# A change to a kernel

A Trainium2 kernel in raw Bass. Each change is traced through the code before it is run; then its result is given, and at the end why.

## The inputs

From the reference program:

~~~python
D_MODEL = 1024
BATCH = 1
SEQ = 1024
DEPTH = 1
DEC_BATCH = 1
DEC_SEQ = 64
PAST_LEN = 512
CHUNK = 64
D_MIX = D_MODEL
D_CONV = D_MIX // 4
D_ATT = D_MIX // 2
D_SC = D_MIX - D_CONV - D_ATT
N_HEADS_B = 8
HEAD_DIM_B = D_ATT // N_HEADS_B
CONV_A_WIDTH = 31
CONV_C_WIDTH = 3
BAND_CHUNKS = 8
BAND_PAST = BAND_CHUNKS * CHUNK
REL_CLIP = 128
N_REL = 2 * REL_CLIP + 1
N_MEM = 256
N_HEADS_X = 4
HEAD_DIM_X = D_MODEL // N_HEADS_X
D_FF = 4 * D_MODEL
EPS = 1e-6
NEG = -1e30
IN_COLS = 2 * D_CONV + 3 * D_ATT + 3 * D_SC
SPLITS = (D_CONV, 2 * D_CONV, 2 * D_CONV + D_ATT, 2 * D_CONV + 2 * D_ATT, 2 * D_CONV + 3 * D_ATT,
          2 * D_CONV + 3 * D_ATT + D_SC, 2 * D_CONV + 3 * D_ATT + 2 * D_SC)
kernel_name = 'hybrid_streaming_encoder_step'
~~~

The reference program's inputs, by name, type and shape:

~~~text
x_prompt: float32 [1, 1024, 1024]
x_sample: float32 [1, 64, 1024]
cache_conv_a: float32 [1, 1, 30, 256]
cache_band_k: float32 [1, 1, 512, 8, 64]
cache_band_v: float32 [1, 1, 512, 8, 64]
cache_conv_c: float32 [1, 1, 2, 256]
cache_mem_k: float32 [1, 1, 256, 4, 256]
cache_mem_v: float32 [1, 1, 256, 4, 256]
mem_prompt: float32 [1, 256, 1024]
norm_mix: float32 [1, 1024]
w_in: float32 [1, 1024, 2816]
conv_a_w: float32 [1, 31, 256]
conv_a_b: float32 [1, 256]
ln_a_g: float32 [1, 256]
ln_a_b: float32 [1, 256]
q_norm: float32 [1, 64]
k_norm: float32 [1, 64]
rel_bias: float32 [1, 8, 257]
conv_c_w: float32 [1, 3, 256]
out_norm: float32 [1, 1024]
w_out: float32 [1, 1024, 1024]
norm_x: float32 [1, 1024]
norm_mem: float32 [1, 1024]
w_xq: float32 [1, 1024, 1024]
w_xk: float32 [1, 1024, 1024]
w_xv: float32 [1, 1024, 1024]
xq_norm: float32 [1, 256]
xk_norm: float32 [1, 256]
w_xo: float32 [1, 1024, 1024]
norm_ff: float32 [1, 1024]
w_up: float32 [1, 1024, 4096]
w_down: float32 [1, 4096, 1024]
~~~

## The kernel

This version passes the check below. Parts that the changes do not touch are left out, as marked.

~~~python
from contextlib import ExitStack
import numpy as np
import concourse.bass as bass
from concourse import mybir
F32 = mybir.dt.float32
F32R = mybir.dt.float32r
ACT = mybir.ActivationFunctionType
ALU = mybir.AluOpType
AX = mybir.AxisListType
P = 128
D = 1024
KT = D // P
SEQ, DEC = 1024, 64
NCH = 3
CH = 364
T = NCH * CH
TOK = SEQ + DEC
NMEM = 256
# ... lines 19 to 22 left out
BLK = [128 * b for b in range(8)] + [T - 128]
BC = [(0, 384, (0, 1, 2)), (384, 768, (3, 4, 5)), (768, T, (6, 7, 8))]
_cols = {}
# ... lines 26 to 29 left out
    _cols[_name] = _n
    _n += _w
NPAR = _n
S_MEM, S_IN, S_OUT, S_XQ, S_XO, S_UP = 0, 16, 38, 46, 54, 62
# ... lines 34 to 53 left out
        self.tile_read = sem("tile_read")
        self.stat_done = sem("stat_done")
        self.stat_read = sem("stat_read")
        self.rc_done = sem("rc_done")
        self.bc_done = sem("bc_done")
        self.bc_used = sem("bc_used")
# ... lines 60 to 86 left out
        self.xa_nrm = sem("xa_nrm")
        self.ya_sig = sem("ya_sig")
        self.ya_done = sem("ya_done")
        self.gn_done = sem("gn_done")
# ... lines 91 to 100 left out
        self.cq_rc = sem("cq_rc")
        self.gq_ready = sem("gq_ready")
        self.rx_ready = sem("rx_ready")
# ... lines 104 to 118 left out
        self.pt_lo = sem("pt_lo")
        self.pv_done = sem("pv_done")
        self.o_used = sem("o_used")
# ... lines 122 to 125 left out
        self.b_lo = sem("b_lo")
# ... lines 127 to 133 left out
        self.xkv_lo = sem("xkv_lo")
# ... lines 135 to 159 left out
def build(nc, xT, memT, slabs, par, rbrev, ctxa, ctxc, kcT, vc, mkcT, mvc,
          o_y, o_ca, o_cc, o_k, o_v, o_kc, o_vc, o_mk, o_mv):
    ctx = ExitStack()
    with ctx:
        base = (nc.sbuf_base + 31) // 32 * 32
        TB = 4 * T
        A0, B0, Y0, W0 = base, base + 16 * TB, base + 32 * TB, base + 40 * TB
        R0 = W0 + 3 * 8192
        def at(name, shape, dt, off):
            return nc.alloc_sbuf_tensor_at(name, shape, dt, offset=off, align_bytes=16)
# ... lines 170 to 172 left out
        B = [at("B_hi", [P, KT * T], F32R, B0), at("B_lo", [P, KT * T], F32R, B0 + 8 * TB)]
# ... lines 174 to 181 left out
        ID = at("ident", [P, P], F32, c0)
        ONE = at("ones", [P, 2], F32, c0 + 512)
        SEL = at("half_sel", [P, 2], F32, c0 + 544)
        PAR = at("params", [P, NPAR], F32, c0 + 576)
# ... lines 186 to 189 left out
        CKC = at("ck_rstd", [P, 8], F32, c1 + 160)
        CQR = at("cq_root", [P, 8, 9, 2], F32, c1 + 192)
        CQC = at("cq_rstd", [P, 8, 9, 2], F32, c1 + 192 + 576)
        EPSC = at("eps", [P, 1], F32, c1 + 192 + 1152)
        GQ = at("gq_scaled", [P, 3], F32, c1 + 192 + 1184)
# ... lines 195 to 200 left out
        MSQ = at("mem_sq", [P, 8, NMEM], F32, B0 + 24576)
        KV = at("mem_kv", [P, 16, NMEM], F32, B0 + 32768)
        VMN = at("mem_v", [P, 2, D], F32, B0 + 49152)
        MSUM = at("mem_sum", [P, NMEM], F32, B0 + 57344)
        RM = at("mem_rstd", [P, NMEM], F32, B0 + 60416)
        RAWM = at("w_raw_mem", [P, 2, D], F32, B0 + 61440)
        def slot(name, i, dt=F32):
            return at(name, [P, T], dt, B0 + i * TB)
        UEW = CA + SEQ + CA + DEC
        UE = at("ua_ext", [P, 2, UEW], F32, B0)
        CAW = UEW - CA
# ... lines 212 to 218 stand in the diff
            o = A0 + 8 * r * TB
            AT.append(BandOperands(
                Q=[at(f"q_hi{r}", [P, T], F32R, o), at(f"q_lo{r}", [P, T], F32R, o + TB)],
                K=[at(f"k_hi{r}", [P, T], F32R, o + 2 * TB), at(f"k_lo{r}", [P, T], F32R, o + 3 * TB)],
# ... lines 223 to 227 left out
        SS = [at(f"scores{r}", [P, 2, 640], F32, B0 + 5120 * r) for r in range(2)]
        BIAS = [at("bias0", [P, 2, 640], F32, B0 + 10240), at("bias1", [P, 2, 640], F32, W0 + 18432)]
        PT = [[at(f"pt_{n}{r}", [P, 4, 256], F32R, W0 + 4096 * (2 * r + x)) for x, n in enumerate(("hi", "lo"))]
              for r in range(2)]
# ... lines 232 to 237 stand in the diff
        ext_d = nc.dram_tensor("bias_ext_d", [8, 768], F32, kind="Internal").ap()
# ... lines 239 to 242 left out
        W2 = [at("w_hi_b", [P, 2, D], F32R, A0 + 2 * TB + 8192), at("w_lo_b", [P, 2, D], F32R, A0 + 2 * TB + 16384)]
        XSQ = [at(f"xq_sq{i}", [P, T], F32, B0 + (6 + i) * TB) for i in range(2)]
        CX, XR = [], []
        for h, (q0, kv0) in enumerate(((B0 + 2 * TB, B0 + 10 * TB), (A0 + 8 * TB, A0 + 12 * TB), (A0, A0 + 4 * TB))):
            CX.append(CrossOperands(
                Q=[at(f"xq_hi{h}", [P, 2 * T], F32R, q0), at(f"xq_lo{h}", [P, 2 * T], F32R, q0 + 2 * TB)],
                KV=[at(f"xkv_hi{h}", [P, 4, 512], F32R, kv0), at(f"xkv_lo{h}", [P, 4, 512], F32R, kv0 + 8192)]))
            XR.append(at(f"xkv_raw{h}", [P, 4, 512], F32, kv0 + 8192))
        CX, XR = CX + CX[1:2], XR + XR[1:2]
        XPT = [at("xpt_hi", [P, 2, 512], F32R, W0 + 8192), at("xpt_lo", [P, 2, 512], F32R, W0 + 8192 + 4096)]
        XS = at("x_scores", [P, 2, 2, NMEM], F32, W0 + 16384)
        HID = TT
        def y(i):
            return Y[:, i * T:(i + 1) * T]
        Y4, Y5 = y(4), y(5)
        PS = ctx.enter_context(nc.psum_tensor("ps", [P, 8, 512], F32))
# ... lines 259 to 263 left out
        def par_col(name, i=0):
            return PAR[:, _cols[name] + i:_cols[name] + i + 1]
        def ps_tile(par):
            return PS[:, 3 * par:3 * par + 3, 0:CH]
        def chunks(ap):
# ... lines 269 to 287 left out
        def dve_split2(e, sl, par):
            e.wait_ge(s.w_hi, sl + 1)
            e.tensor_tensor(W2[1][:, par], RAW2[:, par], W2[0][:, par].bitcast(F32), ALU.subtract).then_inc(s.w_lo, 1)
        def cache_lo(e, j):
            r = AT[j % 2]
            for n, (dst, src) in enumerate(((r.KC, RKC[:, :]), (r.VC, RVC[:, :, :]))):
                e.wait_ge(s.kc_hi, 2 * j + n + 1)
                full = (slice(None),) * len(dst[0].shape)
                e.tensor_tensor(dst[1][full], src, dst[0][full].bitcast(F32), ALU.subtract).then_inc(s.kc_lo, 1)
# ... lines 297 to 311 left out
        def pe_part(e, par, wpar, X, ks, W=None, k0=0, woff=0, first=True, last=True, kwait=None):
            wh, wl = W or (WH, WL)
            for n, k in enumerate(ks):
                if kwait is not None:
                    kwait(k)
                w = slice(woff + k * P, woff + (k + 1) * P)
                for m, (wt, xt) in enumerate(((wh, X[0]), (wh, X[1]), (wl, X[0]))):
                    for c in range(NCH):
                        col = (k0 + k) * T + c * CH
                        ins = e.matmul(PS[:, 3 * par + c, 0:CH], wt[:, wpar, w], xt[:, col:col + CH],
                                       start=(first and n == 0 and m == 0), stop=(last and n == len(ks) - 1 and m == 2))
            if last:
                ins.then_inc(s.tile_done, 1)
# ... lines 325 to 332 left out
            def used(self, n):
                return n - self.other
        def pe_stat(e, cnt, pairs, rhs, bc_seen):
            if cnt.stat:
                e.wait_ge(s.stat_read, cnt.stat)
            if bc_seen:
                e.wait_ge(s.bc_used, bc_seen)
            for b, t0 in enumerate(BLK):
                for n, src in enumerate(pairs):
                    ins = e.matmul(PS[:, 6, 2 * b:2 * b + 2], src[:, t0:t0 + P], rhs[:, :],
                                   start=(n == 0), stop=(n == len(pairs) - 1))
            ins.then_inc(s.stat_done, 1)
            cnt.stat += 1
        def pe_bcast(e, cnt, src, first_wait=None, chunks=(0, 1, 2)):
            def used(n):
                e.wait_ge(s.bc_used, cnt.used(n))
            if first_wait is not None:
                first_wait()
            for c in chunks:
                lo, hi, blocks = BC[c]
                n = cnt.bc
                if c == 0:
                    used(n)
                if c == 1:
                    e.wait_ge(s.stat_read, cnt.stat)
                if c == 2:
                    used(n - 1)
                bank = 6 if c == 1 else 7
                for b in blocks:
                    ins = e.transpose(PS[:, bank, BLK[b] - lo:BLK[b] - lo + P], src(b), ID[:, :])
                ins.then_inc(s.bc_done, 1)
                cnt.bc += 1
        def act_bcast(e, cnt, dst):
            for c, (lo, hi, blocks) in enumerate(BC):
                bank = 6 if c == 1 else 7
                e.wait_ge(s.bc_done, cnt.bc + 1)
                e.activation(dst[:, lo:hi], PS[:, bank, 0:hi - lo], ACT.Copy).then_inc(s.bc_used, 1)
                cnt.bc += 1
        def act_root(e, cnt, dim):
            e.wait_ge(s.stat_done, cnt.stat + 1)
            if cnt.rc:
                e.wait_ge(s.rc_done, cnt.rc)
            e.activation(CRT[:, :], PS[:, 6, 0:18:2], ACT.Sqrt, bias=EPSC[:, :], scale=1.0 / dim)\
                .then_inc(s.stat_read, 1)
            cnt.stat += 1
            cnt.rc += 1
# ... lines 379 to 393 left out
        CUM = [0]
# ... lines 395 to 409 left out
        def xexps(u):
# ... lines 411 to 418 stand in the diff
            return g * 8 + (S_UP + (8 if not isinstance(g, int) or g < N_G - 1 else 4))
# ... lines 420 to 423 left out
        K_AC, K_O = (6, 7, 0, 1), (2, 3, 4, 5)
# ... lines 425 to 427 left out
        def _(sp):
# ... lines 429 to 479 left out
        def _(g):
# ... lines 481 to 525 left out
                g.dma_start(o_cc[1, i], y(i)[:, T - CC:T]).then_inc(s.state_out, 16)
            def load_bias(j):
# ... lines 528 to 534 stand in the diff
                    g.wait_ge(s.bias_in, 16 * j)
                g.dma_start(BIAS[j % 2][:, :, :], bass.AP(rep_d.tensor, 2 * j * 768 + 127,
# ... lines 537 to 540 left out
                g.memset(BIAS[j % 2][0:64, :, 576:640], BIG).then_inc(s.bias_ready, 1)
                g.wait_ge(s.bias_ready, 2 * j + 1)
# ... lines 543 to 549 stand in the diff
                g.dma_start(RKC[:, :], kcT[j]).then_inc(s.cache_in, 16)
                g.dma_start(RVC[:, :, :], vc[:, :, j * P:(j + 1) * P].rearrange("a p n -> p a n")).then_inc(s.cache_in, 16)
            g.wait_ge(s.tile_read, S_IN + 22)
# ... lines 553 to 596 left out
        def _(e):
# ... lines 598 to 651 left out
            for n in range(4):
                e.wait_ge(s.mv_tr, n + 1)
                e.activation(VMN[:, n // 2, (n % 2) * 512:(n % 2) * 512 + 512], PS[:, 6 + n % 2, :], ACT.Copy)\
# ... lines 655 to 658 left out
            def group_sq(n, tiles, ready, cnt_ready):
                e.wait_ge(ready, cnt_ready)
# ... lines 661 to 666 stand in the diff
                    group_sq(0, (y(6), y(7)), s.yc_done, 4)
                if i == 11:
                    act_root(e, cnt, 256)
                if i == 12:
                    act_bcast(e, cnt, BCC)
                if 11 <= i <= 18:
                    j = i - 11
                    e.wait_ge(s.tile_read, S_IN + 10 + j + 1)
                    e.wait_ge(s.stat_done, cnt.stat)
                    e.activation(TT[:, :], QKV[j][:, :], ACT.Square).then_inc(s.qk_sq, 1)
                    e.wait_ge(s.stat_done, cnt.stat + 1)
# ... lines 678 to 680 left out
                if i == 19:
                    e.wait_ge(s.stat_done, cnt.stat + 1)
                    e.activation(CRT[:, :], PS[:, 6, 0:18:2], ACT.Copy, scale=1.0 / 256).then_inc(s.stat_read, 1)
                    cnt.stat += 1
                    act_bcast(e, cnt, BCM)
                    group_sq(1, (y(0), y(1)), s.xa_sub, 2)
                if i == 20:
                    act_root(e, cnt, 256)
                    act_bcast(e, cnt, BCV)
                    for h in range(2):
                        e.wait_ge(s.xa_nrm, h + 1)
# ... lines 692 to 703 stand in the diff
                if j >= 2:
                    e.wait_ge(s.pv_done, 9 * (j - 1))
                e.activation(r.KC[0][:, :], RKC[:, :], ACT.Copy).then_inc(s.kc_hi, 1)
                e.activation(r.VC[0][:, :, :], RVC[:, :, :], ACT.Copy).then_inc(s.kc_hi, 1)
            def q_hi(j):
                e.wait_ge(s.q_nrm, 3 * j + 3)
                e.activation(AT[j % 2].Q[0][:, :], QKV[j][:, :], ACT.Copy).then_inc(s.qk2_hi, 1)
            def k_hi(j):
                e.wait_ge(s.k_nrm, 3 * j + 3)
                e.activation(AT[j % 2].K[0][:, :], QKV[4 + j][:, :], ACT.Copy).then_inc(s.qk2_hi, 1)
            def v_hi(j, c):
                r = AT[j % 2]
                e.wait_ge(s.bc_done, N_ACT_BC + 9 * j + 7 + c)
                bank = 6 if c == 1 else 7
                nb = 3 if c < 2 else 2
                e.activation(r.V[0][:, 3 * c:3 * c + nb], PS[:, bank, 0:nb * P].rearrange("p (b n) -> p b n", n=P),
                             ACT.Copy).then_inc(s.v_hi, 1)
                if c == 2:
                    e.activation(r.V[0][0:64, 8], PS[0:64, bank, 256:384], ACT.Copy).then_inc(s.v_hi, 1)
            def prepare(j, i):
                if i == 0:
                    rstd_heads(j, 0)
# ... lines 726 to 732 stand in the diff
                for x in CHUNKS.get(i, ()):
                    if x >= 6:
                        v_hi(j, x - 6)
            def exps(n):
                _, cols, _ = keys(n)
# ... lines 738 to 751 left out
            def pt_hi(n):
                for p in range(pieces(n)):
                    rows, w = piece(n, p)
                    e.wait_ge(s.t_done, CUM[n] + p + 1)
                    if n >= 2:
                        e.wait_ge(s.pv_done, n - 1)
                        e.wait_ge(s.pt_lo, CUM[n - 1])
                    e.activation(pt_piece(0, n, p), PS[0:rows, 4 + p, 0:w], ACT.Copy).then_inc(s.pt_hi, 1)
            def o_square(i):
                e.wait_ge(s.pad_ready, 9)
                e.wait_ge(s.o_used, 18 * (i + 1))
                if i >= 2:
                    e.wait_ge(s.o_sum, i - 1)
                e.activation(OS[min(i, 1)][:, :], y(2 + i), ACT.Square).then_inc(s.o_sq, 1)
# ... lines 766 to 777 stand in the diff
                pt_hi(n)
                if n + 1 < N_U:
                    exps(n + 1)
                if n:
                    o_out(n - 1)
                if n < 27:
                    prepare(n // 9 + 1, n % 9)
                if n == 28:
                    o_square(0)
# ... lines 787 to 793 left out
                if n in (32, 33):
                    act_split2(e, S_OUT + n - 32, n - 32)
# ... lines 796 to 867 left out
            def xpt_hi(q):
# ... lines 869 to 875 left out
                e.activation(XPT[0][:, :, 0:w], PS[:, k:k + 2, 0:w], ACT.Copy).then_inc(s.x_pthi, 1)
            def xo_hi(q):
                h, g = divmod(q, 3)
                e.wait_ge(s.x_pv, q + 1)
                for d in range(2):
                    lo, c, w = (512 * g, 0, 512) if g < 2 else (SEQ, 64, 64)
                    col = (2 * h + d) * T + lo
                    e.activation(B[0][:, col:col + w], PS[:, 6 + d, c:c + w], ACT.Copy).then_inc(s.x_ohi, 1)
            act_root(e, cnt, 256)
            done = None
            for u in range(N_XU):
                q, last = xgroup(u)
                if last:
                    xpt_hi(q)
                if u + 2 < N_XU:
                    xexp(u + 2)
                if done is not None:
                    xo_hi(done)
                done = q if last else None
                for h, part in X_SPLIT.get(u, ()):
                    x_hi_part(h, part)
                if u in (17, 18):
                    act_split2(e, S_XO + u - 17, u - 17)
# ... lines 899 to 901 left out
            for par in range(2):
                act_split(e, S_XO + 2 + par, par, S_XO)
# ... lines 904 to 931 left out
        def _(e):
# ... lines 933 to 1051 left out
            def conv_c(i, gate, h3, out):
                for j in range(3):
                    w = par_col("conv_c_w", 2 * j + i)
                    src = y(i)[:, j:j + T - CC]
                    if j == 0:
# ... lines 1057 to 1059 left out
                        e.tensor_scalar(gate[:, 0:T - CC], src, w, None, ALU.mult).then_inc(s.c3_done, 1)
                    else:
                        e.wait_ge(s.c3_done, 3 * i + j)
                        e.scalar_tensor_tensor(gate[:, 0:T - CC], src, w, gate[:, 0:T - CC], ALU.mult, ALU.add)\
                            .then_inc(s.c3_done, 1)
            def group_sum(n):
                e.wait_ge(s.g_sq, 2 * n + 2)
# ... lines 1067 to 1072 stand in the diff
                    evac(i, y(4) if c == 0 else y(2))
                elif i in (5, 8):
# ... lines 1075 to 1077 left out
                    e.wait_ge(s.tile_read, S_IN + i + 1)
                    e.tensor_tensor(y(c)[:, CC:CC + SEQ], a[:, 0:SEQ], b[:, 0:SEQ], ALU.mult).then_inc(s.uc_done, 1)
                    e.tensor_tensor(y(c)[:, 2 * CC + SEQ:T], a[:, SEQ:TOK], b[:, SEQ:TOK], ALU.mult)\
# ... lines 1081 to 1105 left out
                        e.scalar_tensor_tensor(y(6 + c), y(6 + c), par_col("out_norm", 6 + c), BCC[:, :],
                                               ALU.mult, ALU.mult).then_inc(s.gn_done, 1)
# ... lines 1108 to 1117 left out
                if i == 20:
                    dve_recip(e, cnt)
                    cnt.bc += 3
                    for h in range(2):
                        e.wait_ge(s.bc_used, cnt.bc)
                        e.wait_ge(s.xa_sub, 2)
                        e.scalar_tensor_tensor(y(h), y(h), par_col("ln_a_g", h), BCV[:, :], ALU.mult, ALU.mult)\
                            .then_inc(s.xa_nrm, 1)
                    for h in range(2):
                        e.wait_ge(s.ya_sig, h + 1)
                        e.scalar_tensor_tensor(y(h), y(h), par_col("ln_a_b", h), SGM[h][:, :], ALU.add, ALU.mult)\
                            .then_inc(s.ya_done, 1)
# ... lines 1130 to 1141 stand in the diff
                e.scalar_tensor_tensor(dst[:, lo:hi], dst[:, lo:hi], gain, PS[:, 6 if c == 1 else 7, 0:hi - lo],
                                       ALU.mult, ALU.mult).then_inc(done, 1)
# ... lines 1144 to 1153 left out
            def prepare(j, i):
                for x in CHUNKS.get(i, ()):
                    if x < 3:
                        heads_nrm(QKV[j], GQ[:, 0:1], s.q_nrm, x)
                    elif x < 6:
                        heads_nrm(QKV[4 + j], par_col("k_norm"), s.k_nrm, x - 3)
                    else:
                        v_lo(j, x - 6)
                    cnt.bc += 1
                if j == 0:
                    if i == 2:
                        cache_lo(e, j)
                    if i in (4, 6):
                        qk_lo(e, j, (i - 4) // 2)
            def biased(n):
                _, cols, off = keys(n)
# ... lines 1170 to 1172 left out
                if n >= 2:
                    e.wait_ge(s.t_done, CUM[n - 1])
# ... lines 1175 to 1180 left out
            def normalise(n):
                _, cols, _ = keys(n)
# ... lines 1183 to 1186 left out
                e.reciprocal(REC[:, m:m + 2], SUM[:, m:m + 2]).then_inc(s.rec_done, 1)
                e.wait_ge(s.rec_done, n + 1)
                for h in range(2):
                    e.tensor_scalar(SS[n % 2][:, h, 0:cols], SS[n % 2][:, h, 0:cols], REC[:, m + h:m + h + 1], None,
                                    ALU.mult).then_inc(s.p_ready, 1)
            def pt_lo(n):
                for p in range(pieces(n)):
                    rows, w = piece(n, p)
# ... lines 1195 to 1206 stand in the diff
                e.memset(y(i)[:, TOK:T], 0.0).then_inc(s.pad_ready, 1)
            e.wait_ge(s.gq_ready, 2)
# ... lines 1209 to 1212 left out
            def b_lo(n, k):
                e.wait_ge(s.b_hi, n + 1)
                sl = slice(k * T, (k + 1) * T)
                e.tensor_tensor(B[1][:, sl], y(k), B[0][:, sl].bitcast(F32), ALU.subtract).then_inc(s.b_lo, 1)
# ... lines 1217 to 1224 stand in the diff
                if n + 1 < N_U:
                    biased(n + 1)
                pt_lo(n)
                if n + 1 < N_U:
# ... lines 1229 to 1234 stand in the diff
                    b_lo(0, 6)
                if n == 31:
                    b_lo(1, 7)
                if n == 32:
                    o_add(2)
                if n in (33, 34):
                    dve_split2(e, S_OUT + n - 33, n - 33)
# ... lines 1242 to 1250 stand in the diff
                if i < 3:
                    o_norm(i + 1)
                e.wait_ge(s.o_nrm, i + 1)
                b_lo(4 + i, 2 + i)
            for par in range(2):
                dve_split(e, S_OUT + 2 + par, par)
            e.wait_ge(s.o_nrm, 4)
            e.memset(ACC[:, :], 0.0).then_inc(s.acc_zero, 1)
            def residual(t0, i, par, norm, src_in, acc0, src0=0):
# ... lines 1260 to 1285 left out
            def xq_nrm(h, chunks):
                e.wait_ge(s.xs_sq, 2 * h + 2)
                for c in chunks:
                    lo, hi, _ = BC[c]
# ... lines 1290 to 1292 left out
                    for k in range(2):
                        ins = e.scalar_tensor_tensor(y(2 * h + k)[:, lo:hi], y(2 * h + k)[:, lo:hi],
# ... lines 1295 to 1347 left out
            def xo_lo(q):
                h, g = divmod(q, 3)
                for d in range(2):
                    lo, c, w = (512 * g, 0, 512) if g < 2 else (SEQ, 64, 64)
# ... lines 1352 to 1357 left out
            for u in range(N_XU):
# ... lines 1359 to 1362 left out
                q, last = xgroup(u)
# ... lines 1364 to 1367 left out
                done = q if last else None
# ... lines 1369 to 1371 left out
                if u == 8:
                    for X in B:
                        e.wait_ge(s.stat_done, N_STAT_X + 4)
                        e.wait_ge(s.xs_sum, 4)
                        e.wait_ge(s.x_pv, 3)
                        e.memset(X[:, :].bitcast(F32).rearrange("p (k t) -> p k t", t=T)[:, :, TOK:T], 0.0)\
                            .then_inc(s.o_pad, 1)
                if u in (17, 18):
                    dve_split2(e, S_XO + u - 17, u - 17)
            xo_lo(done)
            for par in range(2):
                dve_split(e, S_XO + 2 + par, par)
            e.wait_ge(s.tile_read, S_XO)
            e.memset(ACC[:, :], 0.0).then_inc(s.acc_zero, 1)
            e.wait_ge(s.acc_zero, 2)
            for par in range(2):
                residual(S_XO, 0, par, "norm_ff", s.y1_in, 16)
            with e.Fori(1, 4) as i:
                for par in range(2):
                    residual(S_XO, i, par, "norm_ff", s.y1_in, 16)
                    dve_split(e, i * 2 + (S_XO + 2 + par), par)
# ... lines 1393 to 1434 left out
        def _(e):
            cnt = Count()
            e.wait_ge(s.const_ready, 6)
            def mem_tile(par, first=False):
                for k in range(KT):
                    if first:
                        e.wait_ge(s.mem_lo, k + 1)
                    for m, (wt, xt) in enumerate(((WH, MX[0]), (WH, MX[1]), (WL, MX[0]))):
                        ins = e.matmul(PS[:, 3 * par, 0:NMEM], wt[:, par, k * P:(k + 1) * P],
# ... lines 1444 to 1449 left out
            for b in range(2):
                ins = e.matmul(PS[:, 6, 2 * b:2 * b + 2], MSUM[:, b * P:(b + 1) * P], ONE[:, :], start=True, stop=True)
# ... lines 1452 to 1469 left out
            def rc_wait(n):
                return lambda: e.wait_ge(s.rc_done, n)
            def crc(b):
# ... lines 1473 to 1479 left out
            for h in range(4):
                for b in range(2):
                    c = 2 * (2 * h + b)
                    for k in range(2):
                        ins = e.matmul(PS[:, 6, c:c + 2], MSQ[:, 2 * h + k, b * P:(b + 1) * P], ONE[:, :],
# ... lines 1485 to 1490 left out
            for h in range(4):
                for b in range(2):
                    c = 2 * h + b
                    ins = e.transpose(PS[:, 6 + h // 2, (c % 4) * P:(c % 4 + 1) * P],
# ... lines 1495 to 1498 left out
            for n in range(4):
# ... lines 1500 to 1503 left out
                for f in range(4):
                    ins = e.transpose(PS[:, 6 + n % 2, f * P:(f + 1) * P],
                                      KV[:, 8 + 4 * (n % 2) + f, (n // 2) * P:(n // 2 + 1) * P], ID[:, :])
                ins.then_inc(s.mv_tr, 1)
            n_rc = 1
            for i in range(3, 22):
# ... lines 1510 to 1522 left out
                if i == 19:
                    e.wait_ge(s.conv_step, 64)
                    pe_stat(e, cnt, (y(0), y(1)), ONE, cnt.bc)
                    st = cnt.stat
                    pe_bcast(e, cnt, lambda b: CRT[:, b:b + 1].to_broadcast([P, P]), lambda: e.wait_ge(s.stat_read, st))
                if i == 20:
                    e.wait_ge(s.g_sum, 2)
                    pe_stat(e, cnt, (TT[:, :],), ONE, cnt.bc)
                    n_rc += 1
                    pe_bcast(e, cnt, crc, rc_wait(n_rc))
                if i == 21:
# ... lines 1534 to 1540 stand in the diff
                if which < 2:
# ... lines 1542 to 1548 stand in the diff
                        w = P if b < 8 else 64
                        ins = e.transpose(PS[0:w, 6 if c == 1 else 7, (b % 3) * P:(b % 3 + 1) * P],
                                          QKV[8 + j][:, b * P:b * P + w], ID[:, :])
                ins.then_inc(s.bc_done, 1)
                cnt.bc += 1
            def scores(n):
                j, b = divmod(n, 9)
                r = AT[j % 2]
                tiles, cols, _ = keys(n)
                if b == 0:
                    e.wait_ge(s.qk2_lo, 2 * j + 2)
                    e.wait_ge(s.kc_lo, 2 * j + 2)
                if n:
                    e.wait_ge(s.ttr_done, 2 * n)
                q0 = P * b if b < 8 else TOK - P
                if b < 8:
# ... lines 1565 to 1568 left out
                for K, k0, w, bank in parts:
                    for m, (qx, kx) in enumerate(((0, 0), (1, 0), (0, 1))):
                        for h in range(2):
                            rows = slice(64 * h, 64 * h + 64)
                            ins = e.matmul(PS[:, 2 * h + bank, 0:w], r.Q[qx][rows, q0:q0 + P], K[kx][rows, k0:k0 + w],
                                           start=(m == 0), stop=(m == 2))
                ins.then_inc(s.s_done, 1)
            def transposes(n):
                tiles, cols, _ = keys(n)
# ... lines 1578 to 1580 left out
                for kt in range(tiles):
# ... lines 1582 to 1584 left out
                    for h in range(2):
                        ins = e.transpose(PS[0:w, 4 + kt // 2, (kt % 2) * 256 + h * P:(kt % 2) * 256 + h * P + P],
# ... lines 1587 to 1589 left out
            def values(n):
                j, b = divmod(n, 9)
                r = AT[j % 2]
                tiles, cols, _ = keys(n)
# ... lines 1594 to 1597 left out
                for kt in range(tiles):
# ... lines 1599 to 1601 left out
                    for m, (vx, px) in enumerate(((0, 0), (0, 1), (1, 0))):
# ... lines 1603 to 1607 left out
                        ins = e.matmul(PS[:, 7, 0:256], lhs, rhs,
                                       start=(kt == 0 and m == 0), stop=(kt == tiles - 1 and m == 2))
                ins.then_inc(s.pv_done, 1)
            def used(n):
                k = n - N_ACT_BC
                if k <= 0:
                    e.wait_ge(s.bc_used, n)
                    return
                j, k = divmod(k, 9)
                if k == 0:
                    j, k = j - 1, 9
                if k <= 3:
                    e.wait_ge(s.q_nrm, 3 * j + k)
                elif k <= 6:
                    e.wait_ge(s.k_nrm, 3 * j + k - 3)
# ... lines 1623 to 1635 stand in the diff
                    values(n - 1)
                if n + 2 < N_U:
                    scores(n + 2)
                for x in CHUNKS.get(n % 9, ()) if n < 27 else ():
                    if x % 3 == 1:
                        e.wait_ge(s.pt_lo, CUM[n + 1])
# ... lines 1642 to 1662 stand in the diff
                    e.wait_ge(s.tile_read, i * 2 + (S_OUT + par - 1))
                    pe_tile(e, par, par, B)
            def xq_tile(i):
                e.wait_ge(s.w_lo, S_XQ + i + 1)
                e.wait_ge(s.tile_read, S_XQ + i - 1)
# ... lines 1668 to 1674 stand in the diff
            assert cnt.stat == N_STAT_X, cnt.stat
            n_rc += 1
            pe_bcast(e, cnt, crc, rc_wait(n_rc))
            xq_tile(1)
            for h in range(3):
                xq_tile(2 * h + 2)
                if h:
                    pe_bcast(e, cnt, crc, chunks=(2,))
                xq_stat(h)
                xq_tile(2 * h + 3)
                n_rc += 1
                pe_bcast(e, cnt, crc, rc_wait(n_rc), chunks=(0, 1))
            def xscores(u):
                h, p = divmod(u, 5)
                r = CX[h]
                kk = 0 if p < 4 else 2
                if p == 0:
                    e.wait_ge(s.xq_lo, 2 * h + 2)
                    e.wait_ge(s.xkv_lo, 2 * h + 2)
                if u >= 2:
                    e.wait_ge(s.x_exp, xexps(u - 1))
                for b in range(xblocks(u)):
                    q0 = P * (2 * p + b) if p < 4 else TOK - P
                    for n, (k, qx, kx) in enumerate((k, qx, kx) for k in range(2) for qx, kx in ((0, 0), (1, 0), (0, 1))):
                        ins = e.matmul(PS[:, u % 2, b * NMEM:(b + 1) * NMEM], r.Q[qx][:, k * T + q0:k * T + q0 + P],
                                       r.KV[kx][:, kk, k * NMEM:(k + 1) * NMEM], start=(n == 0), stop=(n == 5))
                ins.then_inc(s.x_s, 1)
            def xtransposes(u):
                q, _ = xgroup(u)
# ... lines 1704 to 1706 left out
                for b in range(xblocks(u)):
                    c = (u % 5 % 2) * 2 + b if u % 5 < 4 else 0
                    for k in range(2):
                        ins = e.transpose(PS[:, 2 + 2 * (q % 2) + k, c * P:(c + 1) * P],
                                          XS[:, u % 2, b, k * P:(k + 1) * P], ID[:, :])
                ins.then_inc(s.x_t, 1)
            def xvalues(q):
# ... lines 1714 to 1720 left out
                if q < 2:
                    e.wait_ge(s.bc_used, cnt.used(cnt.bc))
                    e.wait_ge(s.stat_read, cnt.stat)
                for d in range(2):
                    for n, (k, vx, px) in enumerate((k, vx, px) for k in range(2) for vx, px in ((0, 0), (0, 1), (1, 0))):
                        v0 = k * NMEM + d * P
                        ins = e.matmul(PS[:, 6 + d, 0:w], r.KV[vx][:, vv, v0:v0 + P], XPT[px][:, k, 0:w],
                                       start=(n == 0), stop=(n == 5))
                ins.then_inc(s.x_pv, 1)
            e.wait_ge(s.tile_read, S_XO - 1)
            xscores(0)
            xscores(1)
            e.wait_ge(s.tile_read, S_XO)
            pe_bcast(e, cnt, crc, chunks=(2,))
            xq_stat(3)
            done = None
            for u in range(N_XU):
                xtransposes(u)
                if u + 2 < N_XU:
                    xscores(u + 2)
                if done is not None:
                    xvalues(done)
                if u == 3:
                    e.wait_ge(s.x_olo, 2)
                    n_rc += 1
                    pe_bcast(e, cnt, crc, rc_wait(n_rc))
                q, last = xgroup(u)
                done = q if last else None
# ... lines 1749 to 1848 left out
~~~

## The check

Each version is built for the chip and then run in the instruction-level simulator with its race detector on. The run must end, and the outputs must be finite and agree with the reference within bounds. A version can fail by a data race, a semaphore race, a deadlock, NaN or inf, wrong values, a read of memory that it has not written, or a refusal by the build. The simulator fills memory that was never written with NaN and refuses most reads of bytes that still belong to an earlier tile.

## Change 1, to the kernel above

~~~diff
--- before.py
+++ after.py
@@ -212,7 +212,7 @@
         CAV = at("conv_acc", [P, 2, CAW], F32, B0 + 9216)
         QKV = [slot(f"q_raw{j}", 12 + j) for j in range(4)] + [slot(f"k_raw{j}", 8 + j) for j in range(4)] \
             + [slot(f"v_raw{j}", 7 - j) for j in range(4)]
-        BCC, BCM, BCV, BCN = slot("bc_c", 6), slot("bc_mean", 4), slot("bc_var", 0), slot("bc_a", 1)
+        BCC, BCM, BCV = slot("bc_c", 6), slot("bc_mean", 4), slot("bc_var", 0)
         SGM = [slot("sig0", 2), slot("sig1", 3)]
         AT = []
         for r in range(2):
@@ -232,6 +232,7 @@
         PT5 = [[at("pt5_hi0", [P, 256], F32R, W0 + 16384), at("pt5_lo0", [P, 256], F32R, W0 + 17408)],
                [at("pt5_hi1", [P, 256], F32R, W0 + 23552), at("pt5_lo1", [P, 256], F32R, B0 + 15360)]]
         RX = at("rstd_heads", [P, 9, 2, 64], F32, R0)
+        RX0 = at("rstd_heads_q0", [P, 9, 2, 64], F32, B0 + 4128)
         RKC = at("kc_raw", [P, 512], F32, R0 + 4608)
         RVC = at("vc_raw", [P, 4, P], F32, R0 + 6656)
         BX = at("bias_ext", [8, 768], F32, B0 + 5 * TB)
@@ -411,8 +412,8 @@
             return 9 * (u // 5) + 2 * (u % 5)
         def xgroup(u):
             return 3 * (u // 5) + (u % 5) // 2, u % 5 in (1, 3, 4)
-        X_SPLIT = {0: ((1, 0), (1, 1)), 1: ((1, 2),), 2: ((1, 3),), 5: ((2, 0), (2, 1)), 6: ((2, 2),), 7: ((2, 3),),
-                   10: ((3, 0),), 11: ((3, 1), (3, 2)), 12: ((3, 3),)}
+        X_SPLIT = {0: ((1, 0), (1, 1), (1, 2)), 1: ((1, 3),), 3: ((2, 0),), 4: ((2, 1),), 5: ((2, 2),), 6: ((2, 3),),
+                   10: ((3, 0), (3, 1)), 11: ((3, 2),), 12: ((3, 3),)}
         def su(g):
             return g * 8 + (S_UP + 4)
         def sd(g):
@@ -528,7 +529,7 @@
                 if j >= 2:
                     g.wait_ge(s.ttr_done, 18 * (j - 1))
                 else:
-                    g.wait_ge(s.gn_done, 4)
+                    g.wait_ge(s.ya_done, 2)
                     g.wait_ge(s.w_lo, S_OUT)
                     g.wait_ge(s.tile_done, S_OUT)
                 if j >= 1:
@@ -543,7 +544,6 @@
                 g.memset(BIAS[j % 2][64:128, :, 0:64], BIG).then_inc(s.bias_ready, 1)
             def load_cache(j):
                 if j == 0:
-                    g.wait_ge(s.gn_done, 4)
                     g.wait_ge(s.stat_done, 14)
                 else:
                     g.wait_ge(s.kc_lo, 2 * j)
@@ -661,6 +661,18 @@
                 e.wait_ge(s.stat_done, cnt.stat)
                 e.activation(TT[:, :], tiles[0], ACT.Square).then_inc(s.g_sq, 1)
                 e.activation(Y4, tiles[1], ACT.Square).then_inc(s.g_sq, 1)
+            def rstd_heads(j, which):
+                if j == 0 and which == 0:
+                    e.wait_ge(s.cq_rc, 1)
+                    e.wait_ge(s.xa_nrm, 2)
+                elif j == 0:
+                    e.wait_ge(s.stat_done, 14)
+                    e.wait_ge(s.tile_read, S_OUT)
+                else:
+                    e.wait_ge(s.bc_done, N_ACT_BC + 9 * j + 3 * which)
+                e.activation((RX0 if j == which == 0 else RX)[:, :, :, :],
+                             CQC[:, j + 4 * which].unsqueeze(3).to_broadcast([P, 9, 2, 64]), ACT.Copy)\
+                    .then_inc(s.rx_ready, 1)
             for i in range(4, 22):
                 win_split(i)
                 if i == 10:
@@ -692,12 +704,8 @@
                         e.activation(SGM[h][:, :], y(h), ACT.Sigmoid, bias=par_col("ln_a_b", h)).then_inc(s.ya_sig, 1)
                     group_sq(2, (y(0), y(1)), s.ya_done, 2)
                 if i == 21:
+                    rstd_heads(0, 0)
                     act_root(e, cnt, 256)
-                    act_bcast(e, cnt, BCN)
-            def rstd_heads(j, which):
-                e.wait_ge(s.bc_done, N_ACT_BC + 9 * j + 3 * which)
-                e.activation(RX[:, :, :, :], CQC[:, j + 4 * which].unsqueeze(3).to_broadcast([P, 9, 2, 64]), ACT.Copy)\
-                    .then_inc(s.rx_ready, 1)
             def cache_hi(j):
                 r = AT[j % 2]
                 e.wait_ge(s.cache_in, 32 * (j + 1))
@@ -726,7 +734,8 @@
                 if i == 1:
                     cache_hi(j)
                 if i == 3:
-                    rstd_heads(j, 1)
+                    if j:
+                        rstd_heads(j, 1)
                     q_hi(j)
                 if i == 5:
                     k_hi(j)
@@ -766,12 +775,12 @@
             def b_hi(k):
                 e.wait_ge(s.kv_out, 128)
                 e.wait_ge(s.v_lo, 16)
+                e.wait_ge(s.bc_used, N_ACT_BC + 3)
                 e.activation(B[0][:, k * T:(k + 1) * T], y(k), ACT.Copy).then_inc(s.b_hi, 1)
             N_ACT_BC = cnt.bc
-            cnt.bc += 36
-            e.wait_ge(s.cq_rc, 1)
-            e.wait_ge(s.gn_done, 4)
-            for i in range(7):
+            cnt.bc += 39
+            rstd_heads(0, 1)
+            for i in range(1, 7):
                 prepare(0, i)
             exps(0)
             for n in range(N_U):
@@ -1067,6 +1076,13 @@
                 e.tensor_tensor(TT[:, :], TT[:, :], Y4, ALU.add).then_inc(s.g_sum, 1)
             for i in range(4, 22):
                 win_split(i)
+                if i == 21:
+                    e.wait_ge(s.stat_read, 13)
+                    e.reciprocal(CQC[:, :, :, :].rearrange("p j b e -> p (j b e)"),
+                                 CQR[:, :, :, :].rearrange("p j b e -> p (j b e)")).then_inc(s.cq_rc, 1)
+                    e.tensor_scalar(GQ[:, 0:1], par_col("q_norm"), -0.125, None, ALU.mult).then_inc(s.gq_ready, 1)
+                    e.tensor_scalar(GQ[:, 1:3], PAR[:, _cols["xq_norm"]:_cols["xq_norm"] + 2], -0.0625, None, ALU.mult)\
+                        .then_inc(s.gq_ready, 1)
                 if i in (4, 7):
                     c = (i - 4) // 3
                     e.wait_ge(s.ue_done, 4)
@@ -1130,12 +1146,6 @@
                     group_sum(2)
                 if i == 21:
                     dve_recip(e, cnt)
-                    cnt.bc += 3
-                    for h in range(2):
-                        e.wait_ge(s.bc_used, cnt.bc)
-                        e.wait_ge(s.ya_done, 2)
-                        e.scalar_tensor_tensor(y(h), y(h), par_col("out_norm", h), BCN[:, :], ALU.mult, ALU.mult)\
-                            .then_inc(s.gn_done, 1)
             def heads_nrm(dst, gain, done, c):
                 lo, hi, _ = BC[c]
                 e.wait_ge(s.bc_done, cnt.bc + 1)
@@ -1195,12 +1205,6 @@
                     e.wait_ge(s.pt_hi, CUM[n] + p + 1)
                     e.tensor_tensor(pt_piece(1, n, p), PS[0:rows, 4 + p, 0:w], pt_piece(0, n, p).bitcast(F32),
                                     ALU.subtract).then_inc(s.pt_lo, 1)
-            e.wait_ge(s.stat_read, 13)
-            e.reciprocal(CQC[:, :, :, :].rearrange("p j b e -> p (j b e)"),
-                         CQR[:, :, :, :].rearrange("p j b e -> p (j b e)")).then_inc(s.cq_rc, 1)
-            e.tensor_scalar(GQ[:, 0:1], par_col("q_norm"), -0.125, None, ALU.mult).then_inc(s.gq_ready, 1)
-            e.tensor_scalar(GQ[:, 1:3], PAR[:, _cols["xq_norm"]:_cols["xq_norm"] + 2], -0.0625, None, ALU.mult)\
-                .then_inc(s.gq_ready, 1)
             e.wait_ge(s.g_sum, 3)
             e.wait_ge(s.stat_done, 14)
             for i in range(2, 6):
@@ -1217,8 +1221,18 @@
             def o_norm(i):
                 e.scalar_tensor_tensor(y(2 + i), y(2 + i), par_col("out_norm", 2 + i), RSTD[:, :],
                                        ALU.mult, ALU.mult).then_inc(s.o_nrm, 1)
+            def ya_norm(chunks):
+                for c in chunks:
+                    lo, hi, _ = BC[c]
+                    e.wait_ge(s.bc_done, cnt.bc + 1)
+                    for h in range(2):
+                        ins = e.scalar_tensor_tensor(y(h)[:, lo:hi], y(h)[:, lo:hi], par_col("out_norm", h),
+                                                     PS[:, 6 if c == 1 else 7, 0:hi - lo], ALU.mult, ALU.mult)
+                    ins.then_inc(s.bc_used, 1)
+                    cnt.bc += 1
             for i in range(7):
                 prepare(0, i)
+            e.wait_ge(s.ya_done, 2)
             biased(0)
             normalise(0)
             for n in range(N_U):
@@ -1229,6 +1243,10 @@
                     normalise(n + 1)
                 if n < 27:
                     prepare(n // 9 + 1, n % 9)
+                if n == 27:
+                    ya_norm((0, 1))
+                if n == 28:
+                    ya_norm((2,))
                 if n == 29:
                     o_add(1)
                 if n == 30:
@@ -1242,9 +1260,9 @@
             b_lo(2, 0)
             b_lo(3, 1)
             o_add(3)
+            cnt.other = 36
             dve_recip(e, cnt)
             cnt.bc += 3
-            cnt.other = 36
             e.wait_ge(s.bc_used, cnt.used(cnt.bc))
             o_norm(0)
             for i in range(4):
@@ -1534,7 +1552,6 @@
                     e.wait_ge(s.g_sum, 3)
                     pe_stat(e, cnt, (TT[:, :],), ONE, cnt.bc)
                     n_rc += 1
-                    pe_bcast(e, cnt, crc, rc_wait(n_rc))
             def prepare(j, x):
                 which, c = divmod(x, 3)
                 used(cnt.bc - (0, 2, 1)[c])
@@ -1542,7 +1559,8 @@
                     e.wait_ge(s.rx_ready, 2 * j + which + 1)
                     for b in BC[c][2]:
                         t0 = BLK[b] - BC[c][0]
-                        ins = e.transpose(PS[:, 6 if c == 1 else 7, t0:t0 + P], RX[:, b].rearrange("p e d -> p (e d)"),
+                        rx = RX0 if j == which == 0 else RX
+                        ins = e.transpose(PS[:, 6 if c == 1 else 7, t0:t0 + P], rx[:, b].rearrange("p e d -> p (e d)"),
                                           ID[:, :])
                 else:
                     for b in range(3 * c, 3 * c + 3):
@@ -1623,13 +1641,15 @@
                 else:
                     e.wait_ge(s.v_lo, 4 * j + k - 6 + (k == 9))
             N_ACT_BC = cnt.bc
-            e.wait_ge(s.tile_read, S_OUT)
             for x in range(9):
                 prepare(0, x)
+            e.wait_ge(s.tile_read, S_OUT)
             scores(0)
             scores(1)
             for n in range(N_U):
                 transposes(n)
+                if n in (28, 29):
+                    e.wait_ge(s.bc_used, cnt.used(cnt.bc))
                 if n and n - 1 < 27 and (n - 1) % 9 in CHUNKS:
                     used(cnt.bc)
                 if n:
@@ -1642,21 +1662,28 @@
                     else:
                         e.wait_ge(s.o_used, 2 * n)
                     prepare(n // 9 + 1, x)
+                if n in (27, 28):
+                    cnt.other = 36
+                    e.wait_ge(s.o_used, 2 * n)
+                    e.wait_ge(s.pt_lo, CUM[n + 1])
+                    pe_bcast(e, cnt, crc, rc_wait(n_rc), chunks=(0, 1) if n == 27 else (2,))
             values(N_U - 1)
-            def out_part(i, ks, first, base):
+            order = K_AC + K_O
+            def out_part(i, ks):
                 e.wait_ge(s.w_lo, S_OUT + i + 1)
-                pe_part(e, i, i, B, ks, W=W2, first=first, last=not first,
-                        kwait=lambda k: e.wait_ge(s.b_lo, base + ks.index(k) + 1))
-            out_part(0, K_AC, True, 0)
+                pe_part(e, i, i, B, ks, W=W2, first=ks[0] == order[0], last=ks[-1] == order[-1],
+                        kwait=lambda k: e.wait_ge(s.b_lo, order.index(k) + 1))
+            out_part(0, K_AC)
             e.wait_ge(s.o_sum, 3)
             pe_stat(e, cnt, (OS[0][:, :],), ONE, 0)
             n_rc += 1
-            out_part(1, K_AC, True, 0)
+            out_part(1, K_AC[0:2])
             e.wait_ge(s.o_used, 2 * N_U)
-            cnt.other = 36
             pe_bcast(e, cnt, crc, rc_wait(n_rc))
-            out_part(0, K_O, False, 4)
-            out_part(1, K_O, False, 4)
+            out_part(1, K_AC[2:4])
+            for k in K_O:
+                out_part(0, (k,))
+                out_part(1, (k,))
             with e.Fori(1, 4) as i:
                 for par in range(2):
                     e.wait_ge(s.w_lo, i * 2 + (S_OUT + par + 1))
@@ -1668,7 +1695,7 @@
                 pe_tile(e, i % 2, i % 2, A, kwait=(lambda k: e.wait_ge(s.a_lo, 9 + k)) if i == 0 else None)
             def xq_stat(h):
                 e.wait_ge(s.xs_sum, h + 1)
-                pe_stat(e, cnt, (XSQ[0][:, :],), ONE, cnt.used(cnt.bc))
+                pe_stat(e, cnt, (XSQ[0][:, :],), ONE, cnt.used(cnt.bc - 1))
             xq_tile(0)
             e.wait_ge(s.acc_done, 16)
             pe_stat(e, cnt, (ACC[:, :],), ONE, cnt.used(cnt.bc))
~~~

### Trace

1. The hunks in the diff's order.
- BCN (slot 1) is dropped.
- RX0, [P,9,2,64] fp32, is added at B0+4128.
- X_SPLIT has its parts moved between units.
- load_bias waits ya_done 2 instead of gn_done 4.
- load_cache loses gn_done 4.
- ACT: rstd_heads is redefined earlier. rstd_heads(0,0) goes before act_root at i == 21, and act_bcast(BCN) is removed.
- ACT: prepare skips rstd_heads(0,1), b_hi gains a bc_used wait, and cnt.bc += 39.
- DVE: the cq_rc and GQ block moves to i == 21. The ya gain moves to ya_norm at n = 27 and 28, from PSUM banks 7, 6, 7. cnt.other is set earlier.
- PE: pe_bcast at i == 21 is removed, tile_read S_OUT moves after prepare(0, x), and ya broadcasts are added at n = 27 and 28.
- PE: output parts are reordered, and the xq_stat wait becomes cnt.bc - 1.

2. RX0 bytes. 9*2*64*4 = 4608, so RX0 is B0+4128..8736. TB = 4368, so slot 0 (BCV) is 0..4368 and slot 1 is 4368..8736. RX0 overlaps the last 240 bytes of BCV. Does it overwrite live data? BCV is read by the xa_nrm operations, and rstd_heads(0,0) has `e.wait_ge(s.xa_nrm, 2)`. SGM starts at 8736 and is untouched. UE was here earlier, and PE's `e.wait_ge(s.conv_step, 64)` at i == 19 precedes BCV. Any DMA reading the UE tails is in left-out lines.

3. RX0 against scores. SS[0] is 0..5120 and SS[1] is 5120..10240. biased(0) follows all of DVE's prepare(0, i), whose heads_nrm calls waited bc_done for the three q chunks. The PE reads of RX0 have therefore completed. SGM0 under SS[1] is covered by `e.wait_ge(s.ya_done, 2)`.

4. BIAS[0] at B0+10240..15360 overlaps SGM. The last SGM reads are the ya_done operations, so ya_done 2 is the right count. It no longer depends on the out_norm multiply, which touches only y, BCN and the out_norm columns of PAR.

5. Broadcast counts. Let N be N_ACT_BC, now 3 lower on every engine. The heads take bc_done N+1..N+36 and ya takes N+37..N+39. DVE at n = 27 waits cnt.bc+1 = N+37. ACT adds 39, so its RSTD cast waits N+40. bc_used goes N+1..N+3 by ya_norm, then N+4..N+6 by ACT. DVE waits used(N+42) = N+6. b_hi waits N+3. These agree.

6. Moved reciprocal. DVE at i == 21 waits stat_read 13, which ACT increments in its Copy into CRT at i == 19, without needing DVE's i == 21 work. ACT's rstd_heads(0,0) then waits cq_rc 1. There is no cycle: DVE's later dve_recip needs ACT's act_root, which follows rstd_heads.

7. PE's prepare(0, x) now runs before tile_read S_OUT. Tiles use banks 0..5 (3*par..), prepare uses 6 and 7. The V transposes read QKV[8]; by then PE has waited rx_ready 2, and ACT signals it only after `e.wait_ge(s.tile_read, S_OUT)`. RX at R0 lies over TT and the start of RSTD; it is written after `act_root` at i == 21 has waited stat_done 15 on ACT, and after tile_read S_OUT. Both are ordered.

8. The removed pe_bcast took its waits with it: used(n) for c = 0, `e.wait_ge(s.stat_read, cnt.stat)` for c = 1, used(n-1) for c = 2, and rc_wait. What protected bank 6 after the ya statistics? pe_stat 15 writes `PS[:, 6, 2 * b:2 * b + 2]`, columns 0..17. ACT's act_root reads `PS[:, 6, 0:18:2]` and then increments stat_read to 15. The old c = 1 broadcast held PE until that read.

9. PE by hand after pe_stat 15:
- x = 0: c = 0, used(N) waits bc_used N (BCV's last cast), then rx_ready 1. Writes bank 7.
- x = 1: c = 1, used(N+1-2) waits bc_used N-1, already met, then rx_ready 1, already met. Blocks 3, 4, 5 give t0 = 0, 128, 256, so it writes bank 6 columns 0..383.
- x = 2: used(N+1) waits q_nrm 1.

10. Does rx_ready 1 imply that act_root has read bank 6? ACT issues `rstd_heads(0, 0)` and then `act_root(e, cnt, 256)`. The increment belongs to the earlier instruction, and ScalarE is FIFO, so it says nothing about the later read. Does q_nrm 1 help? DVE's first heads_nrm comes after dve_recip, which consumes the root, but PE waits q_nrm 1 only at x = 2, after x = 1 has been issued. Nothing in `prepare`, `used` or the lines between waits stat_read 15.

11. Both sides start from nearly the same point. ACT is released by stat_done 15, and PE goes on after it with only three bank 7 transposes before reaching bank 6. The Trainium skill's PSUM page says TensorE writing and ScalarE reading one bank and quadrant at once is a collision and must be guarded by a semaphore. If the transpose wins, the root is also taken of rstd values. Either way the accesses are unordered.

12. The other places. At n = 27, PE waits o_used 54 and pt_lo CUM[28] before banks 7 and 6; values(27) is held by bc_used N+2 at n = 28, and values(28) by N+3 at n = 29. CRC stays live from i == 21 until n = 28, with no dve_recip between. The output order 6,7,0,1,2,3,4,5 matches b_lo's order, with start on k = 6 and stop on k = 5. X_SPLIT still lists parts 0..3 for each h; its helper is left out.

13. Weighing: the counts and buffers close, but the bank 6 overwrite by prepare(0,1) against act_root's read has no ordering edge on any schedule. A race detector should report it before any value is compared. The forecast is a data race on PSUM bank 6.

Verdict before the run: it fails with a data race (chance of passing: 5 in 100).

### Result

The version failed with a data race.

~~~text
PsumBankConflict: PSUM bank conflict (core 0): Activation READ(ps) and the earlier PE WRITE(ps) both use PSUM bank 6, partitions 0-31, and nothing orders them: the earlier instruction is PE instruction #2180 and engine Activation is only synchronized with PE instructions through #2174.
Prior Instruction I-6729 :  PE Matmult out=[dt.float32@ps_set+3328:[[4096, 128], [1, 128]]] in=[dt.float32@ident_59_set:[[128, 128], [1, 128]], dt.float32@rstd_heads_q0_135_set+640:[[1152, 128], [1, 128]]] start_tensor_calc=True stop_tensor_calc=True is_transpose=True tile_size=(128, 128) tile_position=(0, 0)  update:S[bc_done]++1
Current Instruction I-922 : ACT Activation wait:S[rc_done]>=3 out=[dt.float32@c_root_63_set:[[9, 128], [1, 9]]] in=[dt.float32@ps_set+3072:[[4096, 128], [2, 9]], dt.float32@eps_69_set:[[1, 128], [1, 1]], 0.00390625, 0] func=ActivationFunctionType.Sqrt  update:S[stat_read]++1
~~~

## Trying a fix

Steps 8 to 10 found this. PE #2180, reading `rstd_heads_q0` at +640, is block 5 of `prepare(0, 1)` in bank 6; I-922 is `act_root`, ordered only through #2174. PE must wait for `stat_read` at `cnt.stat`, which left with the removed `pe_bcast`.

~~~diff
--- before.py
+++ after.py
@@ -1642,4 +1642,5 @@
                     e.wait_ge(s.v_lo, 4 * j + k - 6 + (k == 9))
             N_ACT_BC = cnt.bc
+            e.wait_ge(s.stat_read, cnt.stat)
             for x in range(9):
                 prepare(0, x)
~~~

ACT raises `stat_read` to 15 on the root itself, so bank 6 is read before any head transpose. `act_root` needs only `stat_done` 15 and an earlier reciprocal, neither of which follows the new wait, so no cycle forms. The later `ya_norm` counts and bank 6 and 7 reuse close by recount. The remaining risk is a fault that the first one hid, above all in left-out lines around `b_hi` and the moved cross-attention parts. Chance of passing: 80 in 100.

The patched version passed the check.

The pass confirms that holding PE for `stat_read` 15 ends the race. The patch cures it with more order than needed: `prepare(0, 0)`, in bank 7, now waits too; by the code, the same wait just before `prepare(0, 1)` would do. "`act_root` needs only" omits `rstd_heads(0, 0)` before it on ACT, which waits `cq_rc` 1 and `xa_nrm` 2; the run ended, so these waits close no cycle with the new one. The patched version was not run on a chip.

## Why change 1 failed

Engines must be kept apart per PSUM bank and quadrant, as the Trainium skill's PSUM page states. Before the change, the broadcast's chunk 1 wait did this directly. Its `rc_wait(n_rc)`, called before chunk 0, likely did too, through DVE's reciprocal of that root; `dve_recip` is left out. By that page, accesses that overlap on a chip raise a collision error and the colliding read mostly returns wrong data; that was not run here.

The trace in hindsight. The trace's forecast was right. Steps 8 to 10 decided it and hold. The message confirms the pair at block 5, one of the blocks that step 9 lists. Step 2 left the UE tail DMAs to left-out lines, and step 12 left the X_SPLIT helper unseen. The patched version keeps every hunk of the change and adds one wait, so its pass covers RX0, the `cq_rc` move and the ya broadcasts at n = 27 and 28 together in the check, but no run tested one of them alone.

To carry over. When a call that carries waits is removed or moved, list the waits inside its helper and check that the next writer of each PSUM bank and quadrant is still ordered, directly or through a chain of waits, after the last reader there on another engine. A semaphore raised by an earlier instruction on the reader's engine does not cover the read.
